# A change to a kernel

A Trainium2 kernel in raw Bass. Each change is traced through the code before it is run; then its result is given, and at the end why.

## The inputs

From the reference program:

~~~python
D_MODEL = 1024
BATCH = 1
SEQ = 2048
DEPTH = 2
CHUNK = 64
HEAD_DIM = 64
RMS_EPS = 1e-6
ATTN_SCALE = HEAD_DIM ** -0.5
A_HEADS = 4
A_V_DIM = 2 * HEAD_DIM
A_QK = A_HEADS * 2 * HEAD_DIM
A_WIDTH = A_HEADS * A_V_DIM
A_Q_BLOCK = 128
B_HEADS = 8
B_KV_HEADS = 2
B_GROUP = B_HEADS // B_KV_HEADS
B_WIDTH = B_HEADS * HEAD_DIM
B_KV = B_KV_HEADS * HEAD_DIM
WINDOW = 128
WINDOW_CHUNKS = WINDOW // CHUNK
T5_BUCKETS = 32
T5_MAX_DIST = 128
C_HEADS = 16
C_WIDTH = C_HEADS * HEAD_DIM
C_LEFT_CHUNKS = 8
C_BAND = (C_LEFT_CHUNKS + 1) * CHUNK
C_REL_CLIP = 128
EVEN_SIZES = (A_QK, A_QK, A_WIDTH, A_WIDTH, B_WIDTH, B_KV, B_KV, B_WIDTH)
EVEN_IN = 2 * A_QK + 2 * A_WIDTH + 2 * B_WIDTH + 2 * B_KV
EVEN_OUT = A_WIDTH + B_WIDTH
ODD_IN = 4 * C_WIDTH
N_EVEN = (DEPTH + 1) // 2
N_ODD = DEPTH // 2
kernel_name = 'chunk_causal_hybrid_diffattn_swa_chunkattn'
_drawn_inputs = setup_inputs
def setup_inputs(seed: int = 0) -> dict:
    key = jax.random.key(seed)
    ks = jax.random.split(key, 12)
    def nrm(k, shape, scale):
        return jax.random.normal(k, shape, jnp.float32) * scale
    return {
        'x': nrm(ks[0], (BATCH, SEQ, D_MODEL), 1.0),
        'norm_g': 1.0 + nrm(ks[1], (DEPTH, D_MODEL), 0.02),
        'final_g': 1.0 + nrm(ks[2], (D_MODEL,), 0.02),
        't5_table': nrm(ks[3], (T5_BUCKETS, A_HEADS + B_HEADS), 0.2),
        'w_in_even': nrm(ks[4], (N_EVEN, D_MODEL, EVEN_IN), D_MODEL ** -0.5),
        'w_out_even': nrm(ks[5], (N_EVEN, EVEN_OUT, D_MODEL), EVEN_OUT ** -0.5),
        'lam_params': nrm(ks[6], (N_EVEN, 4, HEAD_DIM), 0.1),
        'subln_g': 1.0 + nrm(ks[7], (N_EVEN, A_V_DIM), 0.02),
        'sinks': nrm(ks[8], (N_EVEN, B_HEADS), 0.5),
        'w_in_odd': nrm(ks[9], (N_ODD, D_MODEL, ODD_IN), D_MODEL ** -0.5),
        'w_out_odd': nrm(ks[10], (N_ODD, C_WIDTH, D_MODEL), C_WIDTH ** -0.5),
        'c_rel_bias': nrm(ks[11], (N_ODD, C_HEADS, 2 * C_REL_CLIP + 1), 0.2),
    }
def setup_inputs(seed=0):
    import zlib
    import numpy as np
    out = dict(_drawn_inputs(seed))
    spreads = {}
    factors = {'norm_g': 4.019, 'final_g': 7.758, 'subln_g': 8.0, 'sinks': 64.0, 'c_rel_bias': 7.612}
    for name, (base, spread) in spreads.items():
        noise = np.random.default_rng([zlib.crc32(name.encode()), seed]).standard_normal(out[name].shape)
        drawn = base * np.exp(spread * noise) if base else spread * noise
        out[name] = jnp.asarray(drawn.astype(out[name].dtype))
    for name, factor in factors.items():
        out[name] = (out[name] * factor).astype(out[name].dtype)
    return out
~~~

## The kernel

This version passes the check below. Parts that the changes do not touch are left out, as marked.

~~~python
from contextlib import ExitStack
import concourse.bass as bass
from concourse import mybir
F32 = mybir.dt.float32
F32R = mybir.dt.float32r
ALU = mybir.AluOpType
ACT = mybir.ActivationFunctionType
AX = mybir.AxisListType
P = 128
SEQ, D = 2048, 1024
KC = D // P
TILES = SEQ // P
BLK = 512
NBLK = SEQ // BLK
TPB = BLK // P
HD = 64
EPS = 1e-6
SCALE = HD ** -0.5
A_HEADS, B_HEADS, B_GROUP, C_HEADS = 4, 8, 4, 16
BUCKETS, MAX_DIST = 32, 128
CLIP = 128
LAM_INIT = 0.2
MASKED = 1.0e30
HIGHEST = 3.0e38
NEAR = 2 * P
# ... lines 26 to 28 left out
WMAX = 320
# ... lines 30 to 32 left out
    ratio = MAX_DIST // exact
# ... lines 34 to 47 left out
def sharpen(nc, link, inv, mean, work):
    link(nc.vector.tensor_tensor(work, inv, inv, ALU.mult))
    link(nc.vector.tensor_tensor(work, work, mean, ALU.mult))
    link(nc.vector.tensor_scalar(work, work, -0.5, 1.5, ALU.mult, ALU.add))
    link(nc.vector.tensor_tensor(inv, inv, work, ALU.mult))
class Stage:
    def __init__(self, nc, ctx, name, before=None):
        self.nc, self.ctx, self.name, self.before = nc, ctx, name, before
        self.semaphores = []
    def clear_before(self, eng):
        for sem in self.before.semaphores if self.before else []:
            eng.sem_clear(sem)
    def sb(self, name, shape, dt=F32):
        return self.ctx.enter_context(self.nc.sbuf_tensor(f"{self.name}_{name}", shape, dt))
    def ps(self, name, shape):
        return self.ctx.enter_context(self.nc.psum_tensor(f"{self.name}_{name}", shape, F32))
    def sem(self, name):
        self.semaphores.append(self.ctx.enter_context(self.nc.semaphore(f"{self.name}_{name}")))
        return self.semaphores[-1]
    def sems(self, name, n):
        return [self.sem(f"{name}{i}") for i in range(n)]
def project(nc, before, name, keep, x_dram, g_dram, w_dram, w_loaded, qk, gates, v_cols, scr, src=None):
    with ExitStack() as ctx:
        st = Stage(nc, ctx, name, before)
# ... lines 72 to 74 left out
        w_hi = st.sb("w_hi", [P, 2, KC * WMAX], F32R)
        w_lo = st.sb("w_lo", [P, 2, KC * WMAX], F32R)
# ... lines 77 to 81 left out
        g_sb = st.sb("g", [P, D])
        ssq, mean, root, inv = (st.sb(x, [P, TILES]) for x in ("ssq", "mean", "root", "inv"))
        turned = [st.ps(f"turned{i}", [P, KC, P]) for i in range(2)]
# ... lines 85 to 89 left out
        sq_done, mean_done, root_done, inv_done, xn_done, turned_done, h_hi_done, h_lo_done = (
            st.sem(x) for x in ("sq_done", "mean_done", "root_done", "inv_done", "xn_done", "turned_done", "h_hi_done", "h_lo_done"))
# ... lines 92 to 113 left out
        for factor, turns, col, col_step, row, row_step, n in qk:
            groups.append((turns, [(("qk", factor), [(col + j * SLAB, col_step, min(SLAB, n * P - j * SLAB))],
                                    (row + j * SLAB, row_step)) for j in range((n + 1) // 2)]))
        for turns, col, col_step, row, row_step, n in gates:
            groups.append((turns, [("gate", [(col + j * SLAB, col_step, SLAB)], (row + j * SLAB, row_step)) for j in range(n // 2)]))
        for turns, slabs in v_cols:
# ... lines 120 to 321 left out
            def link(ins):
                links[0] += 1
                ins.then_inc(inv_done, 1)
                dve.wait_ge(inv_done, links[0])
# ... lines 326 to 345 left out
                nc.vector.tensor_scalar(keep["sub_g"][:, :], sub_g, 1.0 - LAM_INIT, None, ALU.mult)
                dve.wait_ge(exps_set, 1)
                chained(nc.vector.tensor_tensor(keep["nlam"][:, :], edots[:, 1:2], edots[:, 0:1], ALU.subtract))
                chained(nc.vector.tensor_scalar(keep["nlam"][:, :], keep["nlam"][:, :], -LAM_INIT, None, ALU.add))
# ... lines 350 to 383 left out
        def _(pe):
            def transposes(t):
                if norm:
                    pe.wait_ge(xn_done, t + 1)
                else:
                    pe.wait_ge(x_loaded[t % 3], 16 * (t // 3 + 1))
                if t >= 2:
                    pe.wait_ge(h_lo_done, t - 1)
                for c in range(KC):
                    last = nc.tensor.transpose(turned[t % 2][:, c, :], x_buf[t % 3][:, c * P:(c + 1) * P], keep["ident"][:, :])
                last.then_inc(turned_done, 1)
            def body(slab, s, ds_, u, du_, turn, before):
# ... lines 396 to 398 left out
                for k in range(units_of(slab)):
# ... lines 400 to 412 left out
                    for c in range(KC):
                        if s == 0 and c % (KC // 2) == 1 and TPB + 2 * k < TILES:
                            transposes(TPB + 2 * k + c // (KC // 2))
                        for wt, ht in ((w_hi, h_hi), (w_hi, h_lo), (w_lo, h_hi)):
                            flags = dict(start=step == 0, stop=step == 3 * KC - 1)
                            step += 1
                            if kind == "v":
                                last = nc.tensor.matmul(acc[v % 4][:, 0:n], ht[:, c, k * P:(k + 1) * P], wt[:, half, c * n:(c + 1) * n], **flags)
                            else:
                                b, cc = divmod(k, n // P)
                                last = nc.tensor.matmul(acc[v % 4][:, :], wt[:, half, c * n + cc * P:c * n + (cc + 1) * P],
                                                        ht[:, c, b * BLK:(b + 1) * BLK], **flags)
                    last.then_inc(mm_done, 1)
            each_slab(pe, body)
        return st
# ... lines 428 to 482 stand in the diff
            b, loaded = h % 2, head_loaded[h % 2][n]
            q_at = (2 * h + m) * HD
            k_at = A_W + q_at
            for part_, at, other in ((scr["qh"], 0, HD), (scr["ql"], HD, 0)):
                eng.dma_start(k_sb[b][m][at:at + HD, cols].bitcast(F32), part_[k_at:k_at + HD, cols]).then_inc(loaded, 16)
                eng.dma_start(q_sb[b][m][0][at:at + HD, cols].bitcast(F32), part_[q_at:q_at + HD, cols]).then_inc(loaded, 16)
# ... lines 489 to 571 stand in the diff
            def link(ins):
                links[0] += 1
                ins.then_inc(chain, 1)
                dve.wait_ge(chain, links[0])
# ... lines 576 to 674 stand in the diff
        q_sb = [st.sb(f"q{b}", [P, SEQ], F32R) for b in range(2)]
        v_sb = st.sb("v", [P, 2, TILES, HD])
        WIDE = (back + 1) * P
        SPARE = 1 if sinks else 0
        MAIN = 4
        BIASES = heads if sinks else 2
        bias = st.sb("bias", [P, BIASES, WIDE + SPARE])
        shifted = st.sb("shifted", [P, 2, WIDE + SPARE]) if sinks else None
        prob = st.sb("prob", [P, 4, WIDE + SPARE])
        prob_t = st.sb("prob_t", [P, 4, WIDE])
        o_out = st.sb("o_out", [P, 2, BLK])
        neg_max = st.sb("neg_max", [P, 4])
        logits = [st.ps(f"logits{i}", [P, 2 * BLK]) for i in range(2)]
        END = BLK + NEAR
        turned = st.ps("turned", [P, 2, BLK])
        turned_far = st.ps("turned_far", [P, BLK])
        o_ps = st.ps("o", [P, BLK])
        HALVES = 2
        HALF = SEQ // HALVES
        head_loaded = [st.sems(f"head_loaded{b}_", HALVES) for b in range(2)]
# ... lines 695 to 697 left out
        bias_loaded = st.sems("bias_loaded", 2)
        bias_masked, bias_set = (st.sem(x) for x in ("bias_masked", "bias_set"))
        qk_done, max_done, exp_done, zero_set, pv_done, o_done = (
            st.sem(x) for x in ("qk_done", "max_done", "exp_done", "zero_set", "pv_done", "o_done"))
        pair_turned, main_copied, far_copied = (st.sem(x) for x in ("pair_turned", "main_copied", "far_copied"))
        stored = st.sems("stored", 2)
        W_PART = D // (heads // 2)
# ... lines 705 to 708 left out
        G = heads * TILES
# ... lines 710 to 723 left out
        for s in range(PAIRS):
            mains.append(mains[-1] + (1 if full(2 * s) == full(2 * s + 1) else 2))
        def main_leaves(eng, copy, s):
            eng.wait_ge(pair_turned, s + 1)
            if s >= 2:
                eng.wait_ge(pv_done, s - 1)
            j, n = 2 * s, full(2 * s + 1) * P
            if full(j) == full(j + 1):
                copy(prob_t[:, j % 4:j % 4 + 2, 0:n], turned[:, :, 0:n]).then_inc(main_copied, 1)
            else:
# ... lines 734 to 739 stand in the diff
            at, other = (0, HD) if name == "qh" else (HD, 0)
            keys, cols = scr[name][k_row:k_row + HD, lo:hi], slice(lo, hi)
            eng.dma_start(q_sb[0][at:at + HD, cols].bitcast(F32), scr[name][q_row:q_row + HD, cols]).then_inc(first_loaded[n], 16)
            eng.dma_start(k_sb[0][0][at:at + HD, cols].bitcast(F32), keys).then_inc(first_loaded[n], 16)
            eng.dma_start(k_sb[0][1][other:other + HD, cols].bitcast(F32), keys).then_inc(first_loaded[n], 16)
            if name == "ql":
                tiles = slice(lo // P, hi // P)
                eng.dma_start(v_sb[:, 0, tiles, :], v_dram[0][:, tiles, :]).then_inc(first_loaded[n], 16)
        def load_qk(eng, h, n):
            b, cols, loaded = h % 2, slice(n * HALF, (n + 1) * HALF), head_loaded[h % 2][n]
# ... lines 750 to 836 left out
        def _(pe):
            def qk(k):
                b, i, w = k // TILES % 2, tile_of(k), width(k)
                for n, (lo, hi) in enumerate(FIRST if k < TILES else ()):
                    if i == lo // P:
                        pe.wait_ge(first_loaded[n], 16 * (LOADS + 1))
                if k >= TILES and i % (TILES // HALVES) == 0:
                    h = k // TILES
                    pe.wait_ge(head_loaded[b][i // (TILES // HALVES)], 16 * LOADS * (h // 2 + (1 if b else 0)))
                if k >= 2:
                    pe.wait_ge(max_done if sinks else exp_done, k - 1)
                s_ps = logits[k % 2]
                cuts = [(END - w * P, BLK, i - w + 1)] if w > 2 else []
                near = min(w, 2)
                cuts.append((END - near * P, END, i - near + 1))
                for lo, hi, tile in cuts:
                    for s in range(2):
                        last = nc.tensor.matmul(s_ps[:, lo:hi], q_sb[b][:, i * P:(i + 1) * P],
                                                k_sb[b][s][:, tile * P:tile * P + hi - lo], start=s == 0, stop=s == 1)
                last.then_inc(qk_done, 1)
            def transposes(s):
                if s >= 1:
                    pe.wait_ge(main_copied, mains[s])
                    if fars[s] > fars[s - 1]:
                        pe.wait_ge(far_copied, fars[s])
                for half in range(2):
                    j = 2 * s + half
                    pe.wait_ge(exp_done, j + 1)
                    for t in range(full(j)):
                        last = nc.tensor.transpose(turned[:, half, t * P:(t + 1) * P], prob[:, j % 4, t * P:(t + 1) * P], keep["ident"][:, :])
                    if long(j):
                        last = nc.tensor.transpose(turned_far[:, half * P:(half + 1) * P], prob[:, j % 4, MAIN * P:WIDE], keep["ident"][:, :])
                last.then_inc(pair_turned, 1)
            def pv(s):
                pe.wait_ge(main_copied, mains[s + 1])
                if fars[s + 1] > fars[s]:
                    pe.wait_ge(far_copied, fars[s + 1])
                if s % GROUP == 0 and s >= GROUP:
                    pe.wait_ge(o_done, s // GROUP)
                at = s % GROUP * P
                j = 2 * s
                h, i = divmod(j, TILES)
                if h >= 1 and h % group < 2 and i % (TILES // HALVES) == 0:
                    pe.wait_ge(v_loaded[h % 2][i // (TILES // HALVES)], 16 * (loads(h) - (0 if h % 2 else 1)))
                for t in range(max(width(j), width(j + 1))):
                    for half in range(2):
                        w = width(j + half)
                        if t < w:
                            last = nc.tensor.matmul(o_ps[half * HD:(half + 1) * HD, at:at + P],
                                                    v_sb[:, j // TILES % 2, tile_of(j + half) - w + 1 + t, :],
                                                    prob_t[:, (j + half) % 4, t * P:(t + 1) * P], start=t == 0, stop=t == w - 1)
                last.then_inc(pv_done, 1)
            if sinks:
                pe.wait_ge(zero_set, len(logits))
            for s in range(PAIRS + 2):
                if s < PAIRS:
                    qk(2 * s)
                    qk(2 * s + 1)
                if 1 <= s <= PAIRS:
                    transposes(s - 1)
                if s >= 2:
# ... lines 898 to 903 stand in the diff
                dve.wait_ge(zero_set, 2)
            def maximum(k):
                b, i, w, j = k // TILES % BIASES, k % TILES, width(k), k % 4
                if i == 0 and (k == 0 or not sinks):
                    dve.wait_ge(bias_set, k // TILES + 1)
                if k >= 4:
                    dve.wait_ge(exp_done, k - 3)
                dve.wait_ge(qk_done, k + 1)
                s = logits[k % 2][:, END - w * P:END + SPARE]
# ... lines 913 to 935 left out
        def _(act):
            def exponential(k):
# ... lines 938 to 942 left out
                source = shifted[:, k % 2, 0:n] if sinks else logits[k % 2][:, END - w * P:END]
                nc.scalar.activation(prob[:, j, 0:n], source, ACT.Exp, bias=neg_max[:, j:j + 1],
                                     scale=-1.0, accum_out=sums[:, h, tile_of(k):tile_of(k) + 1]).then_inc(exp_done, 1)
            def output_leaves(n):
                act.wait_ge(pv_done, (n + 1) * GROUP)
                if n >= 2:
                    act.wait_ge(stored[n % 2], 32 * (n // 2))
# ... lines 950 to 955 stand in the diff
                    exponential(2 * s + 1)
                if 1 <= s <= PAIRS and not sinks:
                    main_leaves(act, nc.scalar.copy, s - 1)
# ... lines 959 to 965 stand in the diff
        g_sb = st.sb("g", [P, 2, KC, BLK])
        m_hi = st.sb("m_hi", [P, 2, KC, P], F32R)
        m_lo = st.sb("m_lo", [P, 2, KC, P], F32R)
        x_sb = st.sb("x", [P, 2, D])
        y_sb = st.sb("y", [P, 2, D])
# ... lines 971 to 982 stand in the diff
        tile_loaded = st.sems("tile_loaded", TPB)
        mixed, hi_done, lo_done, mm_done, y_done = (st.sem(x) for x in ("mixed", "hi_done", "lo_done", "mm_done", "y_done"))
        sq_done, mean_done, root_done, inv_done, normed = (st.sem(x) for x in ("sq_done", "mean_done", "root_done", "inv_done", "normed"))
        ot = scr["ot"].rearrange("(c p) t -> p c t", p=P)
        gt = scr["gt"].rearrange("(c p) t -> p c t", p=P)
        x_v, y_v, n_v = (None if d is None else d.rearrange("(t p) d -> t p d", p=P) for d in (x_dram, y_dram, norm_dram))
        block = ctx.enter_context(nc.Block())
        @block.gpsimd
        def _(pool):
            st.clear_before(pool)
            pool.wait_ge(inverted, 1)
# ... lines 994 to 1000 stand in the diff
                if b >= 2:
                    sp.wait_ge(mixed, TPB * (b - 1))
                    sp.wait_ge(lo_done, TPB * (b - 1))
                for at, n, loaded in [(i * P, P, tile_loaded[i]) for i in range(TPB)] if b == 0 else [(0, BLK, blk_loaded[b % 2])]:
                    for buf, part in ((o_sb, ot), (g_sb, gt)):
                        sp.dma_start(buf[:, b % 2, :, at:at + n], part[:, :, b * BLK + at:b * BLK + at + n]).then_inc(loaded, 16)
# ... lines 1007 to 1047 left out
        def _(dve):
            links = [0]
            def link(ins):
                links[0] += 1
                ins.then_inc(inv_done, 1)
                dve.wait_ge(inv_done, links[0])
            def split(t):
                b = t // TPB
                if b == 0:
                    dve.wait_ge(tile_loaded[t], 32)
                elif t % TPB == 0:
                    dve.wait_ge(blk_loaded[b % 2], 32 * ((b + 1) // 2))
# ... lines 1060 to 1066 stand in the diff
                dve.wait_ge(hi_done, t + 1)
                nc.vector.tensor_tensor(m_lo[:, t % 2, :, :], m, m_hi[:, t % 2, :, :].bitcast(F32), ALU.subtract).then_inc(lo_done, 1)
            nc.vector.reciprocal(inv_sums[:, :, :], sums[:, :, :]).then_inc(inverted, 1)
            split(0)
            dve.wait_ge(gain_loaded, 16)
            for t in range(TILES):
# ... lines 1073 to 1079 left out
                for half in range(2):
                    u = 2 * t + half
                    dve.wait_ge(mm_done, u + 1)
                    cols = slice(half * BLK, (half + 1) * BLK)
                    nc.vector.tensor_tensor(y_sb[:, t % 2, cols], acc[u % 4][:, :], x_sb[:, t % 2, cols], ALU.add).then_inc(y_done, 1)
                dve.wait_ge(sq_done, t + 1)
                nc.vector.tensor_scalar(mean[:, t:t + 1], ssq[:, t:t + 1], 1.0 / D, EPS, ALU.mult, ALU.add).then_inc(mean_done, 1)
                dve.wait_ge(root_done, t + 1)
                link(nc.vector.reciprocal(inv[:, t:t + 1], root[:, t:t + 1]))
                sharpen(nc, link, inv[:, t:t + 1], mean[:, t:t + 1], root[:, t:t + 1])
                nc.vector.scalar_tensor_tensor(out=n_sb[:, t % 2, :], in0=y_sb[:, t % 2, :], scalar=inv[:, t:t + 1],
                                               in1=gain[:, :], op0=ALU.mult, op1=ALU.mult).then_inc(normed, 1)
        @block.tensor
        def _(pe):
# ... lines 1094 to 1102 stand in the diff
                if t + 1 < TILES:
                    spreads(t + 1)
                pe.wait_ge(lo_done, t + 1)
                for half in range(2):
# ... lines 1107 to 1110 left out
                    for c in range(KC):
                        for mt, wt in ((m_hi, w_hi), (m_lo, w_hi), (m_hi, w_lo)):
# ... lines 1113 to 1117 left out
A_W = A_HEADS * 2 * HD
# ... lines 1119 to 1122 left out
C_W = C_HEADS * HD
def trunk(nc, src, out):
    scr = {name: nc.dram_tensor(f"scr_{name}", shape, dt, kind="Internal").ap() for name, shape, dt in (
        ("qh", (2 * C_W, SEQ), F32), ("ql", (2 * C_W, SEQ), F32), ("gt", (D, SEQ), F32), ("ot", (D, SEQ), F32),
        ("v0_a", (SEQ, A_W), F32), ("v0_b", (B_KV // HD, P, TILES, HD), F32), ("v1", (C_HEADS, P, TILES, HD), F32), ("x1", (SEQ, D), F32), ("xn", (SEQ, D), F32),
        ("row_a", (A_HEADS, REL), F32), ("row_b", (B_HEADS, REL), F32), ("row_c", (C_HEADS, REL), F32),
        ("skew_a", (A_HEADS, P, ROW), F32), ("skew_b", (B_HEADS, P, ROW), F32), ("skew_c", (C_HEADS, P, ROW), F32))}
    with ExitStack() as ctx:
        keep = {name: ctx.enter_context(nc.sbuf_tensor(f"keep_{name}", shape, F32)) for name, shape in (
            ("ident", [P, P]), ("sink", [P, B_HEADS]), ("sub_g", [P, 1]), ("nlam", [P, 1]))}
        w_loaded = [ctx.enter_context(nc.semaphore(f"w_loaded{i}")) for i in range(4)]
        x, norm_g = src["x"][0], src["norm_g"]
        def out_weights(name):
            return [mid.enter_context(nc.sbuf_tensor(f"{name}_{part}", [P, KC, D], F32R)) for part in ("hi", "lo")]
        stage = project(nc, None, "p0", keep, x, norm_g[0], src["w_in_even"][0], w_loaded[0],
                        qk=[(-SCALE, 1, 0, 0, 0, 0, 4), (1.0, 1, A_W, 0, A_W, 0, 4), (-SCALE, 1, 4 * A_W, 0, 2 * A_W, 0, 4),
                            (1.0, 1, BK_COL, 0, 3 * A_W, 0, 1)],
                        gates=[(2, 3 * A_W, BG_COL - 3 * A_W, 0, A_W, 4)],
                        v_cols=[(1, [([(2 * A_W, 0, WMAX)], (("v0_a", 0, 0, WMAX // 2), ("v0_a", WMAX // 2, 0, WMAX // 2))),
# ... lines 1142 to 1154 stand in the diff
                        v_cols=[(2, [([(2 * C_W + j * SLAB, 2 * SLAB, SLAB)], (("v1", j * SLAB, 2 * SLAB, SLAB // 2),
                                                                                ("v1", j * SLAB + SLAB // 2, 2 * SLAB, SLAB // 2)))
                                     for j in range(2)])],
                        scr=scr)
        with ExitStack() as mid:
            w_hi, w_lo = out_weights("w_out1")
            sums = mid.enter_context(nc.sbuf_tensor("sums1", [P, C_HEADS, TILES], F32))
            stage = band_attn(nc, stage, "c", keep, scr, C_HEADS, 4, 0, C_W, 1, scr["v1"], scr["skew_c"], 0, False,
                              src["w_out_odd"][0], w_loaded[3], w_hi, w_lo, sums)
            stage = output(nc, stage, "o1", keep, scr, scr["x1"], w_hi, w_lo, None, out, src["final_g"], sums, C_HEADS)
NAMES = ("x", "norm_g", "final_g", "t5_table", "w_in_even", "w_out_even", "lam_params",
# ... lines 1166 to 1172 left out
    src = {name: nc.dram_tensor(f"in_{name}", arrays[f"in_{name}"].shape, F32, kind="ExternalInput").ap() for name in NAMES}
# ... lines 1174 to 1177 left out
~~~

## The check

Each version is built for the chip and then run in the instruction-level simulator with its race detector on. The run must end, and the outputs must be finite and agree with the reference within bounds. A version can fail by a data race, a semaphore race, a deadlock, NaN or inf, wrong values, a read of memory that it has not written, or a refusal by the build. The simulator fills memory that was never written with NaN and refuses most reads of bytes that still belong to an earlier tile.

## Change 1, to the kernel above

~~~diff
--- before.py
+++ after.py
@@ -428,55 +428,59 @@
 def skewed(rows, first, heads):
     one = rows[first:first + 1, 0:1, P - 1:P]
     return bass.AP(tensor=one.tensor, offset=one.offset, ap=[[ROW - 1, P], [P * ROW, heads], [1, NEAR]])
-def diff_attn(nc, before, keep, scr):
+def diff_attn(nc, before, keep, scr, ssq):
     with ExitStack() as ctx:
         st = Stage(nc, ctx, "a", before)
         k_sb = [[st.sb(f"k{b}{m}", [P, SEQ], F32R) for m in range(2)] for b in range(2)]
         q_sb = [[[st.sb(f"q{b}{m}{s}", [P, SEQ], F32R) for s in range(2)] for m in range(2)] for b in range(2)]
         v_sb = st.sb("v", [P, 2, TILES, P])
-        bias = st.sb("bias", [P, A_HEADS, BLK])
-        prob = [[st.sb(f"prob{b}{m}", [P, SEQ]) for m in range(2)] for b in range(2)]
+        PART = 2 * BLK
+        bias = st.sb("bias", [P, A_HEADS, PART])
+        prob = [[st.sb(f"prob{m}{b}", [P, SEQ]) for b in range(3 - m)] for m in range(2)]
         prob_t = st.sb("prob_t", [P, 2, SEQ])
-        out = st.sb("out", [P, A_HEADS * TILES, P])
+        SLOTS = 2 * TPB
+        out = st.sb("out", [P, SLOTS, P])
+        out_t = st.sb("out_t", [P, 2, BLK])
         square = st.sb("square", [P, P])
-        ssq, mean, root, inv = (st.sb(x, [P, A_HEADS * TILES]) for x in ("ssq", "mean", "root", "inv"))
-        part_max = st.sb("part_max", [P, 2, 4])
+        part_max = st.sb("part_max", [P, 2])
         neg_max = st.sb("neg_max", [P, 4])
-        part_sum = st.sb("part_sum", [P, 2, 2, 4])
+        part_sum = st.sb("part_sum", [P, 2, 2, 2])
         row_sum = st.sb("row_sum", [P, 2])
-        inv_sum = st.sb("inv_sum", [P, 4, 2])
+        inv_sum = st.sb("inv_sum", [P, 8, 2])
         ratio = st.sb("ratio", [P, 1])
-        RING = 5
-        logits = [st.ps(f"logits{i}", [P, BLK]) for i in range(RING)]
-        turned = [st.ps(f"turned{i}", [P, BLK]) for i in range(2)]
-        o_ps = st.ps("o", [P, P])
+        RING = 3
+        logits = [st.ps(f"logits{i}", [P, PART]) for i in range(RING)]
+        turned = st.ps("turned", [P, BLK])
+        o_ps = st.ps("o", [P, 2, P])
         head_loaded = [st.sems(f"head_loaded{b}_", NBLK) for b in range(2)]
         bias_loaded, mask_set, chain = (st.sem(x) for x in ("bias_loaded", "mask_set", "chain"))
         qk_done, max_done, exp_done, diff_done, turned_done, prob_t_done, pv_done, out_done, sq_done = (
             st.sem(x) for x in ("qk_done", "max_done", "exp_done", "diff_done", "turned_done", "prob_t_done", "pv_done", "out_done", "sq_done"))
-        mean_done, root_done, norm_done, norm_turned, norm_out, stored = (
-            st.sem(x) for x in ("mean_done", "root_done", "norm_done", "norm_turned", "norm_out", "stored"))
+        out_turned, out_left = (st.sem(x) for x in ("out_turned", "out_left"))
+        stored = st.sems("stored", 2)
         LOADS = 13
         steps = [(h, i) for h in range(A_HEADS) for i in range(TILES)]
+        G = len(steps)
         parts = {}
         part = 0
         for g, (h, i) in enumerate(steps):
             for m in range(2):
                 n = i + 1
-                cuts = list(range(n, 0, -TPB))[::-1]
-                parts[g, m], at = [], 0
-                for end in cuts:
-                    parts[g, m].append((part, at, end - at))
-                    at = end
+                last = min(n, PART // P)
+                parts[g, m] = []
+                for at, tiles in [(0, n - last)] * (n > last) + [(n - last, last)]:
+                    parts[g, m].append((part, at, tiles))
                     part += 1
-        turns = {}
-        group = 0
+        turns, diffs = {}, {}
+        group = pieces = 0
         for g, (h, i) in enumerate(steps):
-            turns[g] = []
+            turns[g], diffs[g] = [], []
             for at in range(0, i + 1, TPB):
                 turns[g].append((group, at, min(TPB, i + 1 - at)))
                 group += 1
-        G = len(steps)
+            for at in range(0, i + 1, 2 * TPB):
+                diffs[g].append((pieces, at, min(2 * TPB, i + 1 - at)))
+                pieces += 1
         block = ctx.enter_context(nc.Block())
         def load_map(eng, h, m, n):
             cols = slice(n * BLK, (n + 1) * BLK)
@@ -489,83 +493,98 @@
                 eng.dma_start(q_sb[b][m][1][other:other + HD, cols].bitcast(F32), part_[q_at:q_at + HD, cols]).then_inc(loaded, 16)
         @block.sync
         def _(sp):
-            for h in range(A_HEADS):
+            def load(h):
                 b = h % 2
-                if h >= 2:
-                    sp.wait_ge(pv_done, TILES * (h - 1))
                 for n in range(NBLK):
                     cols = slice(n * BLK, (n + 1) * BLK)
-                    loaded = head_loaded[b][n]
                     load_map(sp, h, 0, n)
                     if h == 0 and n == 0:
                         continue
                     load_map(sp, h, 1, n)
                     sp.dma_start(v_sb[:, b, n * TPB:(n + 1) * TPB, :],
-                                 scr["v0_a"][cols, h * P:(h + 1) * P].rearrange("(t p) c -> p t c", p=P)).then_inc(loaded, 16)
-            for h in range(A_HEADS):
-                sp.wait_ge(norm_out, NBLK * (h + 1))
-                sp.dma_start(scr["ot"][h * P:(h + 1) * P, :], prob[h // 2][h % 2][:, :]).then_inc(stored, 16)
-            sp.wait_ge(stored, 16 * A_HEADS)
+                                 scr["v0_a"][cols, h * P:(h + 1) * P].rearrange("(t p) c -> p t c", p=P)).then_inc(head_loaded[b][n], 16)
+            load(0)
+            load(1)
+            for n in range(G // TPB):
+                h, r = divmod(n, NBLK)
+                sp.wait_ge(out_left, n + 1)
+                sp.dma_start(scr["ot"][h * P:(h + 1) * P, r * BLK:(r + 1) * BLK], out_t[:, n % 2, :]).then_inc(stored[n % 2], 16)
+                if r == NBLK - 1 and h + 2 < A_HEADS:
+                    sp.wait_ge(pv_done, TILES * (h + 1))
+                    load(h + 2)
+            for b in range(2):
+                sp.wait_ge(stored[b], 16 * (G // TPB // 2))
         @block.gpsimd
         def _(pool):
             st.clear_before(pool)
-            nc.gpsimd.memset(bias[:, :, 0:BLK - NEAR], 0.0).then_inc(mask_set, 1)
+            nc.gpsimd.memset(bias[:, :, 0:PART - NEAR], 0.0).then_inc(mask_set, 1)
+            pool.wait_ge(mask_set, 1)
             pool.wait_ge(bias_loaded, 16)
-            nc.gpsimd.memset(bias[0:HD, :, BLK - HD:BLK], MASKED).then_inc(mask_set, 1)
+            nc.gpsimd.memset(bias[0:HD, :, PART - HD:PART], MASKED).then_inc(mask_set, 1)
+            pool.wait_ge(mask_set, 2)
         @block.tensor
         def _(pe):
-            def qk(g, m, k):
+            def qk(g, m):
                 h, i = steps[g]
-                if k >= len(parts[g, m]):
-                    return
-                if m == 0 and k == 0 and i % TPB == 0:
+                if m == 0 and i % TPB == 0:
                     pe.wait_ge(head_loaded[h % 2][i // TPB], 16 * LOADS * (h // 2 + 1))
-                n, at, tiles = parts[g, m][k]
-                if n >= RING:
-                    pe.wait_ge(exp_done, n - RING + 1)
-                for s in range(2):
-                    q = q_sb[h % 2][m][s][:, i * P:(i + 1) * P]
-                    last = nc.tensor.matmul(logits[n % RING][:, 0:tiles * P], q, k_sb[h % 2][m][:, at * P:(at + tiles) * P],
-                                            start=s == 0, stop=s == 1)
-                last.then_inc(qk_done, 1)
+                for n, at, tiles in parts[g, m]:
+                    if n >= RING:
+                        pe.wait_ge(exp_done, n - RING + 1)
+                    for first in range(0, tiles, TPB):
+                        some = min(TPB, tiles - first)
+                        for s in range(2):
+                            q = q_sb[h % 2][m][s][:, i * P:(i + 1) * P]
+                            last = nc.tensor.matmul(logits[n % RING][:, first * P:(first + some) * P], q,
+                                                    k_sb[h % 2][m][:, (at + first) * P:(at + first + some) * P], start=s == 0, stop=s == 1)
+                    last.then_inc(qk_done, 1)
+            left = [0, 0]
+            def turned_free():
+                if left[0]:
+                    pe.wait_ge(prob_t_done, left[0])
+                if left[1]:
+                    pe.wait_ge(out_left, left[1])
             def transposes(g, k):
                 if k >= len(turns[g]):
                     return
                 n, at, tiles = turns[g][k]
-                pe.wait_ge(diff_done, n + 1)
-                if n >= 2:
-                    pe.wait_ge(prob_t_done, n - 1)
+                pe.wait_ge(diff_done, diffs[g][k // 2][0] + 1)
+                turned_free()
                 for t in range(tiles):
-                    last = nc.tensor.transpose(turned[n % 2][:, t * P:(t + 1) * P], prob[g % 2][0][:, (at + t) * P:(at + t + 1) * P], keep["ident"][:, :])
+                    last = nc.tensor.transpose(turned[:, t * P:(t + 1) * P], prob[0][g % 3][:, (at + t) * P:(at + t + 1) * P], keep["ident"][:, :])
                 last.then_inc(turned_done, 1)
+                left[0] = n + 1
+            def out_transposes(n):
+                pe.wait_ge(out_done, TPB * (n + 1))
+                turned_free()
+                for t in range(TPB):
+                    last = nc.tensor.transpose(turned[:, t * P:(t + 1) * P], out[:, (n * TPB + t) % SLOTS, :], keep["ident"][:, :])
+                last.then_inc(out_turned, 1)
+                left[1] = n + 1
             def pv(g, k):
                 h, i = steps[g]
                 if k >= len(turns[g]):
                     return
                 n, at, tiles = turns[g][k]
                 pe.wait_ge(prob_t_done, n + 1)
-                if k == 0 and g >= 1:
-                    pe.wait_ge(out_done, g)
+                if k == 0 and g >= 2:
+                    pe.wait_ge(out_done, g - 1)
                 for t in range(at, at + tiles):
-                    last = nc.tensor.matmul(o_ps[:, :], prob_t[:, g % 2, t * P:(t + 1) * P], v_sb[:, h % 2, t, :], start=t == 0, stop=t == i)
+                    last = nc.tensor.matmul(o_ps[:, g % 2, :], prob_t[:, g % 2, t * P:(t + 1) * P], v_sb[:, h % 2, t, :], start=t == 0, stop=t == i)
                 if k == len(turns[g]) - 1:
                     last.then_inc(pv_done, 1)
-            for g in range(G + 2):
-                for k in range(NBLK if g < G else 0):
-                    qk(g, 0, k)
-                for k in range(NBLK if g >= 2 else 0):
-                    pv(g - 2, k)
-                for k in range(NBLK if g < G else 0):
-                    qk(g, 1, k)
-                for k in range(NBLK if 1 <= g <= G else 0):
-                    transposes(g - 1, k)
-            for n in range(A_HEADS * NBLK):
-                pe.wait_ge(norm_done, TPB * (n + 1))
-                if n >= 2:
-                    pe.wait_ge(norm_out, n - 1)
-                for t in range(TPB):
-                    last = nc.tensor.transpose(turned[n % 2][:, t * P:(t + 1) * P], out[:, n * TPB + t, :], keep["ident"][:, :])
-                last.then_inc(norm_turned, 1)
+            for g in range(G + 6):
+                if g < G:
+                    qk(g, 0)
+                if g >= 5 and (g - 5) % TPB == TPB - 1:
+                    out_transposes((g - 5) // TPB)
+                for k in range(NBLK):
+                    if k == 2 and g < G:
+                        qk(g, 1)
+                    if 2 <= g < G + 2:
+                        transposes(g - 2, k)
+                    if 3 <= g < G + 3:
+                        pv(g - 3, k)
         @block.vector
         def _(dve):
             links = [0]
@@ -576,99 +595,95 @@
             def maxima(g, m):
                 h, i = steps[g]
                 j = (2 * g + m) % 4
-                earlier = parts[g, m][:-1]
-                for k, (n, at, tiles) in enumerate(earlier):
+                start = HIGHEST
+                if len(parts[g, m]) > 1:
+                    n, at, tiles = parts[g, m][0]
                     dve.wait_ge(qk_done, n + 1)
-                    last = nc.vector.tensor_reduce(out=part_max[:, m, k:k + 1], in_=logits[n % RING][:, 0:tiles * P], axis=AX.X, op=ALU.min)
-                start = HIGHEST
-                if earlier:
-                    link(last)
-                    start = part_max[:, m, 0:1]
-                if len(earlier) > 1:
-                    start = part_max[:, m, 3:4]
-                    link(nc.vector.tensor_reduce(out=start, in_=part_max[:, m, 0:len(earlier)], axis=AX.X, op=ALU.min))
+                    start = part_max[:, m:m + 1]
+                    link(nc.vector.tensor_reduce(out=start, in_=logits[n % RING][:, 0:tiles * P], axis=AX.X, op=ALU.min))
                 n, at, tiles = parts[g, m][-1]
                 dve.wait_ge(qk_done, n + 1)
                 s = logits[n % RING][:, 0:tiles * P]
-                nc.vector.tensor_tensor_reduce(out=s, in0=s, in1=bias[:, h, BLK - tiles * P:BLK], scale=1.0, scalar=start,
+                nc.vector.tensor_tensor_reduce(out=s, in0=s, in1=bias[:, h, PART - tiles * P:PART], scale=1.0, scalar=start,
                                                op0=ALU.add, op1=ALU.min, accum_out=neg_max[:, j:j + 1]).then_inc(max_done, 1)
             def difference(g):
-                h, i = steps[g]
-                k = len(parts[g, 0])
                 dve.wait_ge(exp_done, parts[g, 1][-1][0] + 1)
-                link(nc.vector.reduce_sum(row_sum[:, :], part_sum[:, g % 2, :, 0:k], AX.X))
-                link(nc.vector.reciprocal(inv_sum[:, g % 4, :], row_sum[:, :]))
-                link(nc.vector.scalar_tensor_tensor(out=ratio[:, :], in0=row_sum[:, 0:1], scalar=keep["nlam"][:, 0:1],
-                                                    in1=inv_sum[:, g % 4, 1:2], op0=ALU.mult, op1=ALU.mult))
-                for n, at, tiles in turns[g]:
+                sums = part_sum[:, g % 2, :, 0]
+                if len(parts[g, 0]) > 1:
+                    sums = row_sum[:, :]
+                    link(nc.vector.reduce_sum(sums, part_sum[:, g % 2, :, :], AX.X))
+                link(nc.vector.reciprocal(inv_sum[:, g % 8, :], sums))
+                link(nc.vector.scalar_tensor_tensor(out=ratio[:, :], in0=sums[:, 0:1], scalar=keep["nlam"][:, 0:1],
+                                                    in1=inv_sum[:, g % 8, 1:2], op0=ALU.mult, op1=ALU.mult))
+                for n, at, tiles in diffs[g]:
                     cols = slice(at * P, (at + tiles) * P)
-                    nc.vector.scalar_tensor_tensor(out=prob[g % 2][0][:, cols], in0=prob[g % 2][1][:, cols], scalar=ratio[:, 0:1],
-                                                   in1=prob[g % 2][0][:, cols], op0=ALU.mult, op1=ALU.add).then_inc(diff_done, 1)
+                    nc.vector.scalar_tensor_tensor(out=prob[0][g % 3][:, cols], in0=prob[1][g % 2][:, cols], scalar=ratio[:, 0:1],
+                                                   in1=prob[0][g % 3][:, cols], op0=ALU.mult, op1=ALU.add).then_inc(diff_done, 1)
             def output(g):
                 dve.wait_ge(pv_done, g + 1)
-                nc.vector.tensor_scalar(out[:, g, :], o_ps[:, :], inv_sum[:, g % 4, 0:1], None, ALU.mult).then_inc(out_done, 1)
+                if g >= SLOTS:
+                    dve.wait_ge(sq_done, g - SLOTS + 1)
+                    dve.wait_ge(out_turned, (g - SLOTS) // TPB + 1)
+                nc.vector.tensor_scalar(out[:, g % SLOTS, :], o_ps[:, g % 2, :], inv_sum[:, g % 8, 0:1], None, ALU.mult).then_inc(out_done, 1)
             dve.wait_ge(mask_set, 2)
-            for g in range(G + 2):
+            for g in range(G + 4):
                 if g < G:
                     maxima(g, 0)
                 if 1 <= g <= G:
                     difference(g - 1)
                 if g < G:
                     maxima(g, 1)
-                if g >= 2:
-                    output(g - 2)
-            dve.wait_ge(sq_done, G)
-            nc.vector.tensor_scalar(mean[:, :], ssq[:, :], 1.0 / P, EPS, ALU.mult, ALU.add).then_inc(mean_done, 1)
-            dve.wait_ge(root_done, 1)
-            link(nc.vector.reciprocal(inv[:, :], root[:, :]))
-            sharpen(nc, link, inv[:, :], mean[:, :], root[:, :])
-            for g in range(G):
-                nc.vector.tensor_scalar(out[:, g, :], out[:, g, :], inv[:, g:g + 1], None, ALU.mult).then_inc(norm_done, 1)
+                if g >= 4:
+                    output(g - 4)
         @block.scalar
         def _(act):
             def exponentials(g, m):
                 j = (2 * g + m) % 4
                 act.wait_ge(max_done, 2 * g + m + 1)
-                if g >= 2:
-                    if m == 0:
-                        act.wait_ge(turned_done, turns[g - 2][-1][0] + 1)
-                    else:
-                        act.wait_ge(diff_done, turns[g - 2][-1][0] + 1)
+                if m == 0 and g >= 3:
+                    act.wait_ge(turned_done, turns[g - 3][-1][0] + 1)
+                if m == 1 and g >= 2:
+                    act.wait_ge(diff_done, diffs[g - 2][-1][0] + 1)
                 for k, (n, at, tiles) in enumerate(parts[g, m]):
-                    nc.scalar.activation(prob[g % 2][m][:, at * P:(at + tiles) * P], logits[n % RING][:, 0:tiles * P], ACT.Exp,
+                    nc.scalar.activation(prob[m][g % (3 - m)][:, at * P:(at + tiles) * P], logits[n % RING][:, 0:tiles * P], ACT.Exp,
                                          bias=neg_max[:, j:j + 1], scale=-1.0, accum_out=part_sum[:, g % 2, m, k:k + 1]).then_inc(exp_done, 1)
-            def leave(g):
-                if g >= 2:
+            def leave(g, k):
+                if k >= len(turns[g]):
+                    return
+                if k == 0 and g >= 2:
                     act.wait_ge(pv_done, g - 1)
-                for n, at, tiles in turns[g]:
-                    act.wait_ge(turned_done, n + 1)
-                    nc.scalar.activation(prob_t[:, g % 2, at * P:(at + tiles) * P], turned[n % 2][:, 0:tiles * P], ACT.Copy).then_inc(prob_t_done, 1)
+                n, at, tiles = turns[g][k]
+                act.wait_ge(turned_done, n + 1)
+                nc.scalar.activation(prob_t[:, g % 2, at * P:(at + tiles) * P], turned[:, 0:tiles * P], ACT.Copy).then_inc(prob_t_done, 1)
+            def out_leaves(n):
+                act.wait_ge(out_turned, n + 1)
+                if n >= 2:
+                    act.wait_ge(stored[n % 2], 16 * (n // 2))
+                nc.scalar.activation(out_t[:, n % 2, :], turned[:, :], ACT.Copy, scale=keep["sub_g"][:, 0:1]).then_inc(out_left, 1)
             def squares(g):
+                h, i = steps[g]
                 act.wait_ge(out_done, g + 1)
                 if g >= 1:
                     act.wait_ge(sq_done, g)
-                nc.scalar.activation(square[:, :], out[:, g, :], ACT.Square, accum_out=ssq[:, g:g + 1]).then_inc(sq_done, 1)
-            act.dma_start(bias[:, :, BLK - NEAR:BLK], skewed(scr["skew_a"], 0, A_HEADS)).then_inc(bias_loaded, 16)
+                nc.scalar.activation(square[:, :], out[:, g % SLOTS, :], ACT.Square, accum_out=ssq[:, h, i:i + 1]).then_inc(sq_done, 1)
+            act.dma_start(bias[:, :, PART - NEAR:PART], skewed(scr["skew_a"], 0, A_HEADS)).then_inc(bias_loaded, 16)
             load_map(act, 0, 1, 0)
             act.dma_start(v_sb[:, 0, 0:TPB, :], scr["v0_a"][0:BLK, 0:P].rearrange("(t p) c -> p t c", p=P)).then_inc(head_loaded[0][0], 16)
-            for g in range(G + 3):
+            for g in range(G + 6):
+                if g >= 5 and (g - 5) % TPB == TPB - 1:
+                    out_leaves((g - 5) // TPB)
+                for k in range(2 if 2 <= g < G + 2 else 0):
+                    leave(g - 2, k)
                 if g < G:
                     exponentials(g, 0)
-                if 1 <= g <= G:
-                    leave(g - 1)
+                for k in range(2, NBLK if 2 <= g < G + 2 else 2):
+                    leave(g - 2, k)
                 if g < G:
                     exponentials(g, 1)
-                if g >= 3:
-                    squares(g - 3)
-            act.wait_ge(mean_done, 1)
-            nc.scalar.activation(root[:, :], mean[:, :], ACT.Sqrt).then_inc(root_done, 1)
-            for n in range(A_HEADS * NBLK):
-                h, b = divmod(n, NBLK)
-                act.wait_ge(norm_turned, n + 1)
-                nc.scalar.activation(prob[h // 2][h % 2][:, b * BLK:(b + 1) * BLK], turned[n % 2][:, :], ACT.Copy,
-                                     scale=keep["sub_g"][:, 0:1]).then_inc(norm_out, 1)
+                if 5 <= g < G + 5:
+                    squares(g - 5)
         return st
-def band_attn(nc, before, name, keep, scr, heads, back, q_row, k_row, group, v_dram, skew, o_row, sinks, w_dram, w_loaded, w_hi, w_lo, sums):
+def band_attn(nc, before, name, keep, scr, heads, back, q_row, k_row, group, v_dram, skew, o_row, sinks, w_dram, w_loaded, w_hi, w_lo, sums, ssq=None, rms=None):
     with ExitStack() as ctx:
         st = Stage(nc, ctx, name, before)
         k_sb = [[st.sb(f"k{b}{s}", [P, SEQ], F32R) for s in range(2)] for b in range(2)]
@@ -734,6 +749,9 @@
                 for half in range(2):
                     n = full(j + half) * P
                     copy(prob_t[:, j % 4 + half, 0:n], turned[:, half, 0:n]).then_inc(main_copied, 1)
+        if ssq is not None:
+            mean, root = st.sb("mean", [P, A_HEADS, TILES]), st.sb("root", [P, A_HEADS, TILES])
+            mean_done, root_done, rms_done = (st.sem(x) for x in ("mean_done", "root_done", "rms_done"))
         block = ctx.enter_context(nc.Block())
         def first_piece(eng, n, name):
             lo, hi = FIRST[n]
@@ -898,6 +916,16 @@
                     pv(s - 2)
         @block.vector
         def _(dve):
+            links = [0]
+            def link(ins):
+                links[0] += 1
+                ins.then_inc(rms_done, 1)
+                dve.wait_ge(rms_done, links[0])
+            if ssq is not None:
+                nc.vector.tensor_scalar(mean[:, :, :], ssq[:, :, :], 1.0 / P, EPS, ALU.mult, ALU.add).then_inc(mean_done, 1)
+                dve.wait_ge(root_done, 1)
+                link(nc.vector.reciprocal(rms[:, :, :], root[:, :, :]))
+                sharpen(nc, link, rms[:, :, :], mean[:, :, :], root[:, :, :])
             if sinks:
                 for s_ps in logits:
                     nc.vector.memset(s_ps[:, END:END + 1], 0.0).then_inc(zero_set, 1)
@@ -950,6 +978,9 @@
                 nc.scalar.activation(o_out[:, n % 2, :], o_ps[:, :], ACT.Copy).then_inc(o_done, 1)
             for n in range(len(FIRST)):
                 first_piece(act, n, "ql")
+            if ssq is not None:
+                act.wait_ge(mean_done, 1)
+                nc.scalar.activation(root[:, :, :], mean[:, :, :], ACT.Sqrt).then_inc(root_done, 1)
             for s in range(PAIRS + 2):
                 if s < PAIRS:
                     exponential(2 * s)
@@ -959,7 +990,7 @@
                 if s >= 2 and (s - 2) % GROUP == GROUP - 1:
                     output_leaves((s - 2) // GROUP)
         return st
-def output(nc, before, name, keep, scr, x_dram, w_hi, w_lo, y_dram, norm_dram, gain_dram, sums, heads):
+def output(nc, before, name, keep, scr, x_dram, w_hi, w_lo, y_dram, norm_dram, gain_dram, sums, heads, rms=None):
     with ExitStack() as ctx:
         st = Stage(nc, ctx, name, before)
         o_sb = st.sb("o", [P, 2, KC, BLK])
@@ -971,12 +1002,12 @@
         n_sb = st.sb("n", [P, 2, D])
         gain = st.sb("gain", [P, D])
         inv_sums = st.sb("inv_sums", [P, heads, TILES])
-        wide = st.sb("wide", [P, 2, heads, HD])
-        RAW = KC - heads // 2
+        wide = st.sb("wide", [P, 2, KC, P])
+        EARLIER = KC - heads // 2
         ssq, mean, root, inv = (st.sb(x, [P, TILES]) for x in ("ssq", "mean", "root", "inv"))
         acc = [st.ps(f"acc{i}", [P, BLK]) for i in range(4)]
         junk = st.ps("junk", [P, D])
-        spread = st.ps("spread", [P, KC - RAW, P])
+        spread = st.ps("spread", [P, KC, P])
         inverted, widened, spread_done, scaled = (st.sem(x) for x in ("inverted", "widened", "spread_done", "scaled"))
         gain_loaded = st.sem("gain_loaded")
         blk_loaded, x_loaded, y_stored, n_stored = (st.sems(x, 2) for x in ("blk_loaded", "x_loaded", "y_stored", "n_stored"))
@@ -994,7 +1025,10 @@
             for t in range(TILES):
                 if t >= 2:
                     pool.wait_ge(spread_done, t - 1)
-                nc.gpsimd.tensor_copy(wide[:, t % 2, :, :], inv_sums[:, :, t:t + 1].to_broadcast([P, heads, HD])).then_inc(widened, 1)
+                if EARLIER:
+                    nc.gpsimd.tensor_copy(wide[:, t % 2, 0:EARLIER, :], rms[:, :, t:t + 1].to_broadcast([P, EARLIER, P])).then_inc(widened, 1)
+                nc.gpsimd.tensor_copy(wide[:, t % 2, EARLIER:KC, :].rearrange("p c (h d) -> p (c h) d", d=HD),
+                                      inv_sums[:, :, t:t + 1].to_broadcast([P, heads, HD])).then_inc(widened, 1)
         @block.sync
         def _(sp):
             def load_block(b):
@@ -1060,7 +1094,7 @@
                 tokens = slice(t % TPB * P, (t % TPB + 1) * P)
                 m = o_sb[:, t // TPB % 2, :, tokens]
                 dve.wait_ge(spread_done, t + 1)
-                g = g_sb[:, t // TPB % 2, RAW:KC, tokens]
+                g = g_sb[:, t // TPB % 2, :, tokens]
                 nc.vector.tensor_tensor(g, g, spread[:, :, :], ALU.mult).then_inc(scaled, 1)
                 dve.wait_ge(scaled, t + 1)
                 nc.vector.tensor_tensor(m, m, g_sb[:, t // TPB % 2, :, tokens], ALU.mult).then_inc(mixed, 1)
@@ -1094,9 +1128,9 @@
             def spreads(t):
                 if t >= 1:
                     pe.wait_ge(scaled, t)
-                pe.wait_ge(widened, t + 1)
-                for c in range(KC - RAW):
-                    last = nc.tensor.transpose(spread[:, c, :], wide[:, t % 2, 2 * c:2 * c + 2, :], keep["ident"][:, :])
+                pe.wait_ge(widened, (t + 1) * (2 if EARLIER else 1))
+                for c in range(KC):
+                    last = nc.tensor.transpose(spread[:, c, :], wide[:, t % 2, c, :], keep["ident"][:, :])
                 last.then_inc(spread_done, 1)
             spreads(0)
             for t in range(TILES):
@@ -1142,13 +1176,14 @@
                                      ([(2 * A_W + WMAX, 0, A_W - WMAX), (BV_COL, 0, B_KV)],
                                       (("v0_a", WMAX, 0, A_W - WMAX), ("v0_b", 0, 0, B_KV)))])],
                         scr=scr, src=src)
-        stage = diff_attn(nc, stage, keep, scr)
+        ssq, rms = (ctx.enter_context(nc.sbuf_tensor(name, [P, A_HEADS, TILES], F32)) for name in ("ssq_a", "rms_a"))
+        stage = diff_attn(nc, stage, keep, scr, ssq)
         with ExitStack() as mid:
             w_hi, w_lo = out_weights("w_out0")
             sums = mid.enter_context(nc.sbuf_tensor("sums0", [P, B_HEADS, TILES], F32))
             stage = band_attn(nc, stage, "b", keep, scr, B_HEADS, 1, 2 * A_W, 3 * A_W, B_GROUP, scr["v0_b"], scr["skew_b"], A_W, True,
-                              src["w_out_even"][0], w_loaded[1], w_hi, w_lo, sums)
-            stage = output(nc, stage, "o0", keep, scr, x, w_hi, w_lo, scr["x1"], scr["xn"], norm_g[1], sums, B_HEADS)
+                              src["w_out_even"][0], w_loaded[1], w_hi, w_lo, sums, ssq, rms)
+            stage = output(nc, stage, "o0", keep, scr, x, w_hi, w_lo, scr["x1"], scr["xn"], norm_g[1], sums, B_HEADS, rms)
         stage = project(nc, stage, "p1", keep, scr["xn"], None, src["w_in_odd"][0], w_loaded[2],
                         qk=[(-SCALE, 1, 0, 0, 0, 0, 4), (-SCALE, 1, 2 * SLAB, 0, 2 * SLAB, 0, 4), (1.0, 2, C_W, 2 * SLAB, C_W, 2 * SLAB, 4)],
                         gates=[(2, 3 * C_W, 2 * SLAB, 0, 2 * SLAB, 4)],
~~~

### Trace

1. The hunks, in order.
- `diff_attn` buffers: `bias` becomes [P,4,1024]; five `prob` buffers; `out` has 8 slots; `out_t` is new. PSUM holds three `logits` of [P,1024], one `turned`, and `o_ps` [P,2,P]. New semaphores are `out_turned`, `out_left` and two `stored`. `parts` has at most two entries, `diffs` eight tiles each.
- SP stores `out_t` per block and loads head h+2. Pool gains two waits.
- PE: `turned_free`, `out_transposes`, `pv` into `o_ps[:, g % 2, :]`, a new loop order.
- DVE and ACT: new lags, the norm tail removed, `ssq[:, h, i]` written.
- `band_attn`: `mean`, `root`, `rms` with three semaphores.
- `output`: `wide` [P,2,KC,P], `spread` [P,KC,P], two Pool copies.
- `trunk`: `ssq_a`, `rms_a`.

2. Does it fit? PSUM in `diff_attn` is 3×2 + 1 + 1 = 8 banks. In `output` it is 4 + 2 + 2 = 8. SBUF in `diff_attn`, in KiB: k 32, q 64, v 16, bias 16, prob 40, prob_t 16, out 4, out_t 4, which gives 192 plus under 2, against about 208. The two new persistent tensors add 512 bytes; the buffers of `project` are left out, so that total cannot be formed. Each `qk` matmul starts at column 0 or 512 and writes at most 512 columns, one bank.

3. Can the queues deadlock? For i ≥ 8, step g has parts n..n+3.
- `qk(g,0)` needs the exponentials of parts n−3 and n−2, from ACT trip g−1.
- `qk(g,1)` needs part n, from `exponentials(g,0)`. That follows `leave(g-2,0)` and `leave(g-2,1)`, whose transposes PE issues at k=0,1, before `qk(g,1)` at k=2.
- `transposes(g-2,3)` needs `leave(g-2,2)`, which follows `exponentials(g,0)`, already released.
- `leave(g-2,0)` waits `pv_done` ≥ g−3, reached in PE trip g−1.
- `out_transposes(0)` in trip 8 waits `out_done` ≥ 4; `output(3)` runs in DVE trip 7. `output(8)` in trip 12 waits `out_turned` ≥ 1 and `sq_done` ≥ 1, from trips 8 and 5.
- The last block n=15 falls on g=68, inside `range(70)`; `squares(63)` is also at 68.
- Head 2 loads after `out_left` ≥ 4 (trip 20) and `pv_done` ≥ 16; `qk(32,0)` needs it in trip 32. Each block has 6 + 6 + 1 = 13 DMAs, equal to `LOADS`.
Every wait points to an earlier trip or an earlier position, so no cycle forms.

4. Reuse of SBUF slots.
- `prob[0][g % 3]` is rewritten after `turned_done` covers step g−3; `prob[1][g % 2]` after `diff_done` covers g−2.
- `part_sum[:, g % 2]` is rewritten by `exponentials(g+2,0)` behind `max_done`, which DVE raises after the linked reads in `difference(g)`. With one part only index 0 is read; with two parts both indices are written before `reduce_sum`.
- `neg_max` column j returns at g+2, after `difference(g)` has waited for `exp_done` of (g,1).
- `inv_sum[:, g % 8]` is read in trip g+4 and rewritten in trip g+9, with links between.
- `out` slot g%8 waits for both readers, `sq_done` and `out_turned`.
- `out_t[:, n % 2]` waits `stored[n % 2]` ≥ 16·(n//2). DMA n on that semaphore cannot issue before `out_left` ≥ n+1, so only earlier stores fill the count.
All of these close.

5. The single `turned` bank. Both PE writers call `turned_free()`, which waits for the last `leave` and the last `out_leaves` recorded in `left`. ACT reads only after `turned_done` or `out_turned`. Writer and reader alternate strictly.

6. `o_ps` is [P,2,P] fp32, 1024 bytes per partition, so both halves lie in one 2 KiB bank on all four quadrants. The old wait was `pe.wait_ge(out_done, g)`. The new one is `pe.wait_ge(out_done, g - 1)`, which covers `output(g-2)` only. Does anything keep `pv(g)` apart from `output(g-1)`, which reads the other half?
- Both sit in trip g+3. `output(g-1)` follows `maxima(g+3,1)`, which waits `qk_done` for `qk(g+3,1)`.
- PE issues `pv(g,0)` and `pv(g,1)` before `qk(g+3,1)`. The Trainium skill, "PSUM — Partial Sum Buffer", states that matmuls start and complete in program order, so these two groups finish before the read. For i ≤ 7 there are no further groups, and steps 0 to 7 are safe.
- At g=8, `turns[8]` has three entries, and `pv(8,2)` writes tile t=8 into `o_ps[:, 0, :]` after `qk(11,1)`. Its own wait is `prob_t_done` for step 8, from ACT trip 10. The `transposes(9,2)` before it waits `diff_done` from DVE trip 10 and `leave(9,1)` from ACT trip 11. The latest `out_done` that ACT has seen is from `squares(5)`, value 6, so `output(7)` is not implied.
- In the other direction, `output(7)` waits `pv_done` ≥ 8, meaning `pv(7)`, and `pv(8,2)` is what raises the count to 9.
So the PE write of `o_ps[:, 0, :]` and the DVE read of `o_ps[:, 1, :]` are unordered. The same page says that two engines on one bank and quadrant collide even at disjoint columns, and that the guard must be per bank. The pair recurs for i = 8 to 15 of every head; at the last step, `pv(63)` has no later `qk` at all to place it before `output(62)`.

7. Does `start=t == 0` damage the other half? It clears the written-bits of the whole bank but not the data. `pv(g-1)` has finished accumulating by then, so the values survive.

8. `band_attn` additions. `mean` goes to ACT behind `mean_done`, `root` returns behind `root_done`, and the reciprocal and `sharpen` are linked on `rms_done`. All 64 entries of `ssq` are written by `squares(0..63)` in the previous stage. `link` is called only when `ssq` is given, so the undefined `rms_done` of stage "c" is never evaluated. The rest of that DVE block is left out.

9. `output`. For "o0", `EARLIER` = 8 − 4 = 4, matching the four heads of `rms`; for "o1" it is 0. In "o0" PE waits `widened` ≥ 2(t+1). Pool cannot start tile t+2 before `spread_done` ≥ t+1; its two copies write disjoint columns of SBUF. `spread[:, c, :]` holds `rms` of head c per token, and it multiplies gate chunk c, while `sub_g` is applied per partition in `out_leaves`. The product equals the former normalisation.

10. The two new Pool waits on `mask_set` follow Pool's own increments to 1 and 2, and DVE still waits for 2. Nothing changes for the readers of `bias`.

11. Weighing. Space, liveness, semaphore counts and arithmetic hold on the printed lines. The one fault is step 6: a PE write and a DVE read of the `o_ps` bank with no ordering chain on any schedule, first at `pv(8,2)` against `output(7)`. The bytes are disjoint, so the version would pass if the detector compared addresses only; the Trainium skill does not say how the simulator tracks banks. The forecast is a failure by PSUM bank conflict in `diff_attn`.

Verdict before the run: it fails with a data race (chance of passing: 23 in 100).

### Result

The version failed with a data race.

~~~text
PsumBankConflict: PSUM bank conflict (core 0): DVE READ(a_o) and the earlier PE WRITE(a_o) both use PSUM bank 7, partitions 0-31, and nothing orders them: the earlier instruction is PE instruction #3112 and engine DVE is only synchronized with PE instructions through #3109.
Prior Instruction I-5431 :  PE Matmult wait:S[a_prob_t_done]>=15 out=[dt.float32@a_o_set:[[256, 128], [1, 128]]] in=[dt.float32@a_v_set+1024:[[4096, 128], [1, 128]], dt.float32@a_prob_t_set+1024:[[4096, 128], [1, 128]]] start_tensor_calc=False stop_tensor_calc=True tile_size=(128, 128) tile_position=(0, 0)  update:S[a_pv_done]++1
Current Instruction I-8033 : DVE TensorScalarPtr wait:S[a_pv_done]>=8 out=[dt.float32@a_out_set+896:[[1024, 128], [1, 128]]] in=[dt.float32@a_o_set+128:[[256, 128], [1, 128]], dt.float32@a_inv_sum_set+14:[[16, 128], [1, 1]]] op0=AluOpType.mult reverse0=False op1=AluOpType.bypass reverse1=False apply_transpose=False is_tensor_scalar_addr=False is_scalar_tensor_tensor=False is_tensor_tensor_scan=False negate_second_output=False  update:S[a_out_done]++1
~~~

## Trying a fix

Step 6 found this fault. The PE matmul, with `a_prob_t_done` >= 15, is `pv(8,2)`; the DVE read, with `a_pv_done` >= 8, is `output(7)`. A repair needs `out_done` >= g before `pv(g,0)`, and `output` ahead of `maxima(g, 0)`, since `maxima(g, 1)` needs a later `qk`.

~~~diff
--- before.py
+++ after.py
@@ -568,6 +568,6 @@
                 n, at, tiles = turns[g][k]
                 pe.wait_ge(prob_t_done, n + 1)
-                if k == 0 and g >= 2:
-                    pe.wait_ge(out_done, g - 1)
+                if k == 0 and g >= 1:
+                    pe.wait_ge(out_done, g)
                 for t in range(at, at + tiles):
                     last = nc.tensor.matmul(o_ps[:, g % 2, :], prob_t[:, g % 2, t * P:(t + 1) * P], v_sb[:, h % 2, t, :], start=t == 0, stop=t == i)
@@ -628,4 +628,6 @@
             dve.wait_ge(mask_set, 2)
             for g in range(G + 4):
+                if g >= 4:
+                    output(g - 4)
                 if g < G:
                     maxima(g, 0)
@@ -634,6 +636,4 @@
                 if g < G:
                     maxima(g, 1)
-                if g >= 4:
-                    output(g - 4)
         @block.scalar
         def _(act):
~~~

Every group of `pv` now starts after the previous `output`, and `output` still waits for its own `pv_done`, so the bank alternates. `output(g-1)` opens DVE trip g+3 and needs only PE trip g+2, so no cycle forms. The remaining risk lies in the stages that the first failure hid: `squares(63)` raises `sq_done` to 64, which no printed line awaits before `band_attn` reads `ssq`. That rests on the end of the block, so a pass is likely but not sure. Chance of passing: 83 in 100.

The patched version passed the check.

The pass confirms the wait with the earlier `output`. It is a cure; the patched version was not run on a chip. It gives up the overlap of `pv(g)` with `output(g-1)`, so the second half of `o_ps` no longer buys one. "`output` ahead of `maxima(g, 0)`" is more than needed: ahead of `maxima(g, 1)` would do by the code, untested. Nor must the wait stand before `pv(g,0)` at every step: where `qk(g+3,1)` exists, step 6 already places the first two groups before the read, so there a wait before `pv(g,2)` with `output` in its old place would do by the code, untested. "needs only PE trip g+2" omits `sq_done` and `out_turned`, which come from earlier trips.

## Why change 1 failed

The rule comes from the Trainium skill, "PSUM — Partial Sum Buffer": two engines may not use one bank and quadrant at once, even at disjoint columns. Before the change, `pe.wait_ge(out_done, g)` in `pv` protected the bank. A chip would be harmed whenever the two accesses overlap in time: by that page the run ends with status 1004 and colliding reads mostly return wrong data.

The trace in hindsight. The forecast of a failure was right, and step 6 decided it. One detail of step 3 is false: at i = 8 the step before has only two parts, so part n−3 comes from ACT trip g−2, not g−1; the wait still points to an earlier trip. The message settles the doubt of step 11: for these two instructions on different engines in PSUM, the detector compares bank and quadrant, not addresses only.

Step 2 left the `project` space total open, and step 8 rested on left-out lines. The patched version leaves that code alone, so its pass settles both for the build and the simulator only. Step 9 bounded Pool at tile t+2 without showing that the `widened` increments arrive in order; those lines too passed unchanged. The lags of step 3 ran to the end with `output` moved to the start of its DVE trip; the order as first written was not run past the conflict. No second fault appeared.

To carry over. When a change double-buffers a PSUM tensor and loosens the wait by one step, compute the bytes per partition: two slots inside one 2 KiB bank on the same quadrants are still one resource. Then check that every access to one slot, read or write, is ordered against every access by a different engine to the other slot.
